# A change to a kernel

A Trainium2 kernel in raw Bass. Each change is traced through the code before it is run; then its result is given, and at the end why.

## The inputs

From the reference program:

~~~python
D_MODEL = 1024
BATCH = 1
SEQ = 1024
DEPTH = 1
DEC_BATCH = 8
DEC_SEQ = 4
PAST_LEN = 8192
PAGE_SIZE = 128
N_META = 16
CHUNK = 64
EPS = 1e-6
SSM_EXPAND = 2
D_INNER = SSM_EXPAND * D_MODEL
SSM_HEAD_DIM = 64
SSM_HEADS = D_INNER // SSM_HEAD_DIM
SSM_GROUPS = 4
SSM_STATE = 128
SSM_CONV = 4
SSM_XBC = D_INNER + 2 * SSM_GROUPS * SSM_STATE
GDN_HEADS = 8
GDN_DK = 128
GDN_DV = 128
GDN_CONV = 4
GDN_QKV = GDN_HEADS * (2 * GDN_DK + GDN_DV)
D_FF = 2816
FFN_CONV = 3
IN_SIZES = (D_INNER, SSM_XBC, SSM_HEADS, GDN_QKV, GDN_HEADS, GDN_HEADS, GDN_HEADS * GDN_DV, D_MODEL, D_MODEL)
IN_DIM = sum(IN_SIZES)
kernel_name = "hybrid_ssd_gdn_convffn_meta_step"
~~~

The reference program's inputs, by name, type and shape:

~~~text
x_prompt: float32 [1, 1024, 1024]
x_sample: float32 [8, 4, 1024]
state_ssm: float32 [1, 8, 32, 64, 128]
state_ssm_conv: float32 [1, 8, 3, 3072]
state_gdn: float32 [1, 8, 8, 128, 128]
state_gdn_conv: float32 [1, 8, 3, 3072]
state_ffn_conv: float32 [1, 8, 2, 2816]
meta_tokens: float32 [16, 1024]
norm_mix_w: float32 [1, 1024]
w_in: float32 [1, 1024, 11312]
ssm_conv_w: float32 [1, 4, 3072]
ssm_conv_b: float32 [1, 3072]
ssm_dt_bias: float32 [1, 32]
ssm_a_log: float32 [1, 32]
ssm_d: float32 [1, 32]
ssm_norm_w: float32 [1, 2048]
gdn_conv_w: float32 [1, 4, 3072]
gdn_dt_bias: float32 [1, 8]
gdn_a_log: float32 [1, 8]
gdn_norm_w: float32 [1, 128]
w_ssm_out: float32 [1, 2048, 1024]
w_gdn_out: float32 [1, 1024, 1024]
w_o: float32 [1, 1024, 1024]
norm_ffn_w: float32 [1, 1024]
w_up: float32 [1, 1024, 5632]
ffn_conv_w: float32 [1, 3, 2816]
ffn_conv_b: float32 [1, 2816]
w_down: float32 [1, 2816, 1024]
norm_f_w: float32 [1024]
~~~

## The kernel

This version passes the check below. Parts that the changes do not touch are left out, as marked.

~~~python
from contextlib import ExitStack, contextmanager
import numpy as np
import concourse.bass as bass
from concourse import mybir
ALU = mybir.AluOpType
ACT = mybir.ActivationFunctionType
AX = mybir.AxisListType.X
F32 = mybir.dt.float32
F32R = mybir.dt.float32r
BF16 = mybir.dt.bfloat16
P = 128
DM = 1024
KD = DM // P
META, SEQ, NB, NT = 16, 1024, 8, 4
TP = META + SEQ
TS = NB * NT
T = TP + TS
C = 104
NC = TP // C
HS, PS, G = 32, 64, 4
HPG = HS // G
HG = 8
H = HS + HG
# ... lines 24 to 32 left out
TT = -(-T // P)
# ... lines 34 to 39 left out
class Event:
    def __init__(self, nc, name, per=1):
        self.sem, self.per = nc.alloc_semaphore(name), per
    def at(self, rnd, k=None):
        return self.per * rnd + (self.per if k is None else k) + 1
    def ahead(self, rnd):
        return self.per * rnd + 1
class Loads:
# ... lines 48 to 50 left out
    def prime(self, eng):
        for s in self.sems:
            eng.sem_inc(s, self.primed)
    def at(self, rnd):
        return 16 * self.dmas * (rnd + 1) + self.primed
    def ahead(self, rnd):
        return 16 * self.dmas * rnd + self.primed
def prime(eng, *events):
    for e in events:
        eng.sem_inc(e.sem, 1)
def bcast(ap, n):
    return ap.unsqueeze(2).to_broadcast([ap.shape[0], ap.shape[1], n])
def bmid(ap, n):
    return ap.unsqueeze(1).to_broadcast([ap.shape[0], n, ap.shape[1]])
# ... lines 65 to 68 left out
def transpose_bank(pe, bank, sources, n, ident):
    for i, s in enumerate(sources):
        ins = pe.transpose(bank[0:s.shape[1], i * n:(i + 1) * n], s, ident[0:n, 0:n])
    return ins
def norm_phase(nc, tag, x, w_in, ones, hi=None, lo=None, out=None, x_in=None, con=None, masks=None):
    with phase(nc) as ctx:
# ... lines 75 to 79 left out
        ps = ctx.enter_context(nc.psum_tensor(f"{tag}_ps", [P, 3, 512], F32))
        if con is not None:
            masks_raw = sb("c_raw", [P, N_MASK])
            made, masks_in = Event(nc, "c_made"), Loads(nc, "c_masks_in", 1)
# ... lines 84 to 204 left out
        ps = ctx.enter_context(nc.psum_tensor("gps", [P, 6, 512], F32))
# ... lines 206 to 270 left out
            act.activation(tab["E"][0:C, :, :], acc[0:C, :, :], ACT.Exp).then_inc(ev["decays_done"].sem, 1)
# ... lines 272 to 286 left out
            dve.memset(tab["naccT"][96:P, :], 1.0).then_inc(ev["ones_set"].sem, 1)
# ... lines 288 to 340 left out
                                     in1=tab["E"][0:C, :, HS:H], op0=ALU.mult, op1=ALU.mult).then_inc(ev["be_done"].sem, 1)
# ... lines 342 to 345 left out
def project_phase(nc, d, hi, lo, scratch, sums, first, sel):
    CT = XT + GT
    UW, UP = 3 + TP + 7 * NB, TP + 7 * NB
    with phase(nc) as ctx:
# ... lines 350 to 357 left out
        ps = ctx.enter_context(nc.psum_tensor("pps", [P, 6, 512], F32))
# ... lines 359 to 361 left out
        def pair(name, per=1):
# ... lines 363 to 504 left out
        def _(pool):
            prime(pool, *old_put, *new_got)
            pool.wait_ge(consts_in.sems[0], consts_in.at(0))
            with pool.Fori(0, CT // 2) as i:
                for u in range(2):
                    pool.wait_ge(tap[u].sem, tap[u].ahead(i))
                    pool.tensor_copy(
                        seqs(U[:, u, :])[:, :, 0:3],
                        old[:, bass.ds(2 * i + u, 1), :].rearrange("p a (b t) -> p (a b) t", t=3)).then_inc(old_put[u].sem, 1)
                    pool.wait_ge(evacuated[u].sem, evacuated[u].at(i))
                    pool.tensor_copy(new[:, bass.ds(2 * i + u, 1), 0:3], U[:, u:u + 1, TP:TP + 3]).then_inc(new_got[u].sem, 1)
                    pool.tensor_copy(
                        new[:, bass.ds(2 * i + u, 1), 3:27].rearrange("p a (b t) -> p (a b) t", t=3),
                        seqs(U[:, u, :])[:, :, 4:7]).then_inc(new_got[u].sem, 1)
def scan_phase(nc, d, tab, con, scratch, mixed, sums, running, chunk0=None):
# ... lines 520 to 526 stand in the diff
    XG, ZG = HPG * PS, NHB * P
    tag = "run" if running else "scan"
    with phase(nc) as ctx:
        sb = allocator(ctx, nc)
        def buf(name, shape, dt=F32):
            return sb(f"{tag}_{name}", shape, dt)
        sel = [con["selT"]] + ([] if running else [buf("sel", [P, H, C], BF16)])
        cd = [buf("chunk0", [P, NSCAN, c])] if running else [chunk0, buf("chunk1", [P, NSCAN, c])]
# ... lines 535 to 543 stand in the diff
        tmp = buf("tmp", [P, XG])
        btok, cbs = buf("btok", [P, G, P]), buf("cb", [P, G, c])
        wg = buf("wg", [P, 2, 4, c])
# ... lines 547 to 550 left out
        S = buf("S", [P, nseq, HG, P])
        if running:
            hb_ = buf("h", [P, HPL, NB, XG])
            cm, km, qm = buf("cm", [P, NB, G, c]), buf("km", [P, NB, HG, c]), buf("qm", [P, NB, HG, c])
            bm, kwm = buf("bm", [P, 2, P]), buf("kwm", [P, 2, NHB, P])
        else:
            h = buf("h", [P, HS, PS])
# ... lines 558 to 578 stand in the diff
        loaded = Loads(nc, f"{tag}_loaded", len(cd))
        sums_in = Loads(nc, f"{tag}_sums_in", len(cd))
        stored = Loads(nc, f"{tag}_stored", len(cd))
        consts_in = Loads(nc, f"{tag}_consts_in", 1, 3)
        state_in, state_out = Loads(nc, f"{tag}_S_in", 1), Loads(nc, f"{tag}_S_out", 1, NB // 2 if running else 1)
# ... lines 584 to 591 stand in the diff
            E("m_x", 4), E("m_B"), E("m_CB"), E("m_sseg", 8), E("m_in", 4), E("m_inter", 4), E("m_h", 4 * nseq),
# ... lines 593 to 604 stand in the diff
        v_xdt, v_wg, v_y1, v_tmp, v_y2, v_h0, v_h1, v_yz, v_yms, v_ys = (
            E("v_xdt", 4), E("v_wg", 8), E("v_y1", 4), E("v_tmp", 4), E("v_y2", 4), E("v_h0", 4),
            E("v_h1", 4 * nseq), E("v_yz", 4), E("v_yms"), E("v_ys", 4))
        v_rq, v_oqs = E("v_rq"), E("v_oqs")
        v_cm, v_km, v_qm = E("v_cm"), E("v_km"), E("v_qm")
        p_y0 = E("p_y0", 4)
        p_kw, p_mat, p_wx, p_bm, p_kwm = E("p_kw"), E("p_mat", 2 * levels), E("p_wx", 4), E("p_bm", 4 * NB), E("p_kwm", 2 * NB)
# ... lines 612 to 622 left out
        def at(tile, t, n=c):
            return tab[tile][0:n, bass.ds(t, 1), :].rearrange("p a m -> p (a m)")
# ... lines 625 to 627 left out
        def _(sp):
# ... lines 629 to 685 left out
            sp.wait_ge(stored.sems[0], stored.at(0 if running else NC // 2 - 1))
# ... lines 687 to 693 stand in the diff
                for k in range(4):
                    ins = pe.transpose(ps[0:c, bk, k * P:(k + 1) * P], cd[place][:, tile + k, :], ident[:, :])
                return ins
            def k_in(u, r):
                pe.wait_ge(loaded.sems[u], 8 * (r - u) + 16 if not running else 16)
                for hb in range(2):
                    turn(u, E_[hb], 32 + 4 * hb).then_inc(m_k.sem, 1)
            def q_sizes(r):
                pe.wait_ge(a_qsq.sem, a_qsq.at(r))
                for hd in range(HG):
                    ins = pe.matmul(ps[0:c, E_[2], hd:hd + 1], qsq[:, hd, :], con["ones"][:, 0:1], start=True, stop=True)
                ins.then_inc(m_qss.sem, 1)
            def turn_out(r):
                for hb in range(2):
# ... lines 708 to 718 stand in the diff
                        free = a_sdec if running else v_wg
                        pe.wait_ge(free.sem, free.at(r, n - 1))
# ... lines 721 to 727 stand in the diff
                        pe.wait_ge(v_h1.sem, v_h1.ahead(r))
# ... lines 729 to 754 left out
                def ssd_rest(g):
# ... lines 756 to 763 left out
                    for b in range(nseq):
# ... lines 765 to 770 left out
                        lhs = bm[0:c, b % 2, :] if running else btok[0:c, g, :]
                        pe.matmul(ps[:, E_[2 - 2 * (b % 2)], :], lhs, wx[0:c, g * HPG:(g + 1) * HPG, :].rearrange(
                            "p h v -> p (h v)"), start=True, stop=True).then_inc(m_h.sem, 1)
                def turn_in(bk, tile):
                    return turn(u, bk, tile)
                def four(bk, hb, w, lhs, rhs):
                    for n in range(NHB):
                        hd = NHB * hb + n
                        l, m = lhs(hd), rhs(hd)
                        ins = pe.matmul(ps[0:l.shape[1], bk, n * w:(n + 1) * w], l, m, start=True, stop=True)
                    return ins
                pe.wait_ge(loaded.sems[u], 8 * (r - u) + 16 if not running else 16)
# ... lines 783 to 789 stand in the diff
                for g in range(G):
                    if first:
                        pe.wait_ge(a_k.sem, a_k.at(r))
                        pe.wait_ge(v_ss.sem, v_ss.at(r))
# ... lines 794 to 799 stand in the diff
                pe.wait_ge(v_xdt.sem, v_xdt.at(r, 2))
                pe.wait_ge(a_x.sem, a_x.at(r, 2))
                for g in range(G):
                    ins = pe.matmul(bank(E_[1], G, c)[0:c, g, :], ch[:, 16 + g, :], ch[:, 20 + g, :],
                                    start=True, stop=True)
                ins.then_inc(m_CB.sem, 1)
# ... lines 806 to 811 stand in the diff
                pe.wait_ge(v_kbn.sem, v_kbn.at(r))
                pe.wait_ge(v_vb.sem, v_vb.at(r))
                for hb in range(2):
                    transpose_bank(pe, ps[:, B[hb], :], [kbn[0:c, NHB * hb + n, :] for n in range(NHB)], c, ident).then_inc(m_kbT.sem, 1)
# ... lines 816 to 822 stand in the diff
                ssd_inside(0)
                if not first:
                    pe.wait_ge(v_on.sem, v_on.ahead(r))
# ... lines 826 to 847 stand in the diff
                        pe.wait_ge(v_wg.sem, v_wg.at(r))
                        k_in(1 - u, r + 1)
# ... lines 850 to 860 stand in the diff
                if running:
# ... lines 862 to 865 left out
                if running:
                    pe.wait_ge(state_in.sems[0], state_in.at(0))
                    pe.wait_ge(v_km.sem, v_km.at(0))
# ... lines 869 to 871 left out
                def with_state(bk, hb, plain, masked):
                    for n in range(NHB):
                        hd = NHB * hb + n
                        for b in range(nseq):
                            ins = pe.matmul(ps[0:c, bk, n * P:(n + 1) * P], masked[:, b, hd, :] if running else plain(hd),
# ... lines 877 to 889 stand in the diff
                    pe.wait_ge(a_vn.sem, a_vn.at(r, hb + 1))
                    four(A[hb], hb, P, lambda n: qkT[0:c, n, :], lambda n: vn[0:c, n, :]).then_inc(m_AV.sem, 1)
                for b in range(nseq):
                    for hb in range(2):
                        n = 2 * b + hb
                        if b == 0:
                            pe.wait_ge(v_o1.sem, v_o1.at(r, hb + 1))
# ... lines 897 to 903 left out
                for g in range(G):
# ... lines 905 to 907 left out
                    if g == 2:
                        pe.wait_ge(v_h1.sem, v_h1.at(r))
                        if not last:
                            pe.wait_ge(v_ss.sem, v_ss.at(r + 1, 1))
                    if g < 2 and not last:
                        pe.wait_ge(a_k.sem, a_k.at(r + 1, g + 1))
                    transpose_bank(pe, ps[:, E_[g], :], [
                        y[0:c, g * HPG + 2 * n:g * HPG + 2 * n + 2, :].rearrange("p h v -> p (h v)")
                        for n in range(4)], c, ident).then_inc(m_yT.sem, 1)
# ... lines 917 to 921 left out
            pe.wait_ge(v_o2.sem, v_o2.at(last_round))
            turn_out(last_round)
# ... lines 924 to 930 stand in the diff
                act.wait_ge(loaded.sems[u], 8 * (r - u) + 16 if not running else 16)
                for hb in range(2):
                    act.wait_ge(m_k.sem, m_k.at(r, hb + 1))
                    act.wait_ge(v_kn.sem, v_kn.ahead(r))
                    act.activation(kraw[0:c, NHB * hb:NHB * hb + NHB, :], bank(E_[hb], NHB, P)[0:c], ACT.Copy).then_inc(a_k.sem, 1)
                act.wait_ge(m_qss.sem, m_qss.ahead(r))
                act.activation(qsq[:, :, :], cd[u][:, 24:32, :], ACT.Square).then_inc(a_qsq.sem, 1)
            def k_squares(r):
                act.wait_ge(a_k.sem, a_k.at(r))
                if not isinstance(r, int) or r:
                    act.wait_ge(m_oT.sem, m_oT.ahead(r - 1))
# ... lines 942 to 953 left out
            def body(t, u, r, first, last):
                ch = cd[u]
                def copy4(out, bk, ev, w):
                    act.activation(out, bank(bk, NHB, w)[0:out.shape[0]], ACT.Copy).then_inc(ev.sem, 1)
                def ssd_decay(g):
                    for half in range(2):
                        n = 2 * g + half
                        act.wait_ge(m_sseg.sem, m_sseg.at(r, n + 1))
# ... lines 962 to 964 left out
                        act.activation(sdec[0:c, half, :, :] if running else seg, seg, ACT.Exp).then_inc(a_sdec.sem, 1)
# ... lines 966 to 976 stand in the diff
                act.wait_ge(m_CB.sem, m_CB.at(r))
                act.wait_ge(v_wg.sem, v_wg.ahead(r))
                act.activation(cbs[0:c, :, :], bank(E_[1], G, c)[0:c], ACT.Copy).then_inc(a_cb.sem, 1)
                ssd_decay(0)
                for hb in range(2):
                    act.wait_ge(m_kT.sem, m_kT.at(r, hb + 1))
                    act.wait_ge(m_KS.sem, m_KS.ahead(r))
                    copy4(kT[:, NHB * hb:NHB * hb + NHB, :], A[hb], a_kT, c)
                for hb in range(2):
                    act.wait_ge(m_kbT.sem, m_kbT.at(r, hb + 1))
                    copy4(kbT[:, NHB * hb:NHB * hb + NHB, :], B[hb], a_kbT, c)
# ... lines 988 to 1004 stand in the diff
                        k_and_q(1 - u, r + 1)
                    if l == 4 and not last:
# ... lines 1007 to 1023 left out
                act.activation(yss[0:c, 3, :], yss[0:c, 2, :], ACT.Exp, scale=-0.5).then_inc(a_yrs.sem, 1)
                if not last:
                    kq_scale(1 - u, r + 1)
                for hb in range(2):
                    act.wait_ge(m_VN.sem, m_VN.at(r, hb + 1))
                    copy4(vn[0:c, NHB * hb:NHB * hb + NHB, :], A[hb], a_vn, P)
                act.wait_ge(a_yrs.sem, a_yrs.at(r))
                for g in range(G):
                    yg = y[0:c, g * HPG:(g + 1) * HPG, :]
                    act.activation(yg, yg, ACT.Copy, scale=yss[0:c, 3, g:g + 1]).then_inc(a_yn.sem, 1)
# ... lines 1034 to 1039 stand in the diff
            kq_scale(0, 0)
            chunks(act, body)
            out_scale(last_round)
# ... lines 1043 to 1051 stand in the diff
                dve.memset(h[:, :, :], 0.0).then_inc(zeroed.sem, 1)
            else:
# ... lines 1054 to 1056 left out
            def heads(hb):
                return slice(NHB * hb, NHB * hb + NHB)
            def kq_sizes(r):
                dve.wait_ge(m_qss.sem, m_qss.at(r))
                dve.tensor_scalar(ss[0:c, 1, :], ps[0:c, E_[2], 0:HG], EPS, None, ALU.add).then_inc(v_ss.sem, 1)
                dve.wait_ge(a_ksq.sem, a_ksq.at(r))
                dve.tensor_reduce(be[0:c, 0, :], sqr[0:c, :, :], AX, ALU.add).then_inc(v_kss.sem, 1)
# ... lines 1064 to 1093 left out
            def body(t, u, r, first, last):
# ... lines 1095 to 1115 left out
                                               bcast(at("E", t)[:, g * HPG:(g + 1) * HPG], PS), ALU.mult).then_inc(v_tmp.sem, 1)
# ... lines 1117 to 1156 left out
                dve.wait_ge(v_kn.sem, v_kn.at(r))
                dve.wait_ge(m_AV.sem, m_AV.ahead(r))
                dve.wait_ge(m_SU.sem, m_SU.ahead(r))
                dve.tensor_tensor(kbn[0:c, :, :], kn[0:c, :, :], bcast(beta, P), ALU.mult).then_inc(v_kbn.sem, 1)
                for hb in range(2):
                    dve.wait_ge(m_v.sem, m_v.at(r, hb + 1))
                    dve.tensor_tensor(vb[0:c, heads(hb), :], bank(B[hb], NHB, P)[0:c],
                                              bcast(beta[:, heads(hb)], P), ALU.mult).then_inc(v_vb.sem, 1)
# ... lines 1165 to 1167 left out
                for hb in range(2):
# ... lines 1169 to 1186 stand in the diff
                if running:
                    dve.wait_ge(a_kT.sem, a_kT.at(0))
                    for b in range(NB):
                        cols = con["seq_cols"][:, b * TS:(b + 1) * TS]
                        ins = dve.tensor_tensor(km[:, b, :, :], kT[:, :, :], bmid(cols, HG), ALU.mult)
# ... lines 1192 to 1213 stand in the diff
                        ssd_group(l + 1)
# ... lines 1215 to 1222 left out
                dve.tensor_scalar(yss[0:c, 1, :], yss[0:c, 0, :], 1.0 / XG, EPS, ALU.mult, ALU.add).then_inc(v_yms.sem, 1)
                for hb in range(2):
                    dve.wait_ge(m_KS.sem, m_KS.at(r, hb + 1))
# ... lines 1226 to 1237 left out
                                              bcast(at("E", t)[:, HS + NHB * hb:HS + NHB * hb + NHB], P), ALU.mult).then_inc(v_o1.sem, 1)
# ... lines 1239 to 1271 left out
        def _(pool):
            prime(pool, p_y0, p_mat, p_wx, p_kw, p_bm, p_kwm)
            pool.wait_ge(consts_in.sems[0], consts_in.at(0))
# ... lines 1275 to 1291 stand in the diff
                    pool.wait_ge(m_h.sem, m_h.ahead(r))
                    hs = slice(g * HPG, (g + 1) * HPG)
                    pool.tensor_tensor(wx[0:c, hs, :], xdt[0:c, hs, :], bcast(at("W", t)[:, hs], PS), ALU.mult).then_inc(p_wx.sem, 1)
                    pool.wait_ge(a_x.sem, a_x.at(r, g + 1))
                    pool.tensor_tensor(y[0:c, hs, :], y[0:c, hs, :], bcast(drow[0:c, hs], PS), ALU.mult).then_inc(p_y0.sem, 1)
                for l in range(levels):
                    mask(l)
                pool.wait_ge(v_kn.sem, v_kn.at(r))
                pool.wait_ge(m_SU.sem, m_SU.ahead(r))
                pool.tensor_tensor(kw[0:c, :, :], kn[0:c, :, :], bcast(at("W", t)[:, HS:H], P), ALU.mult).then_inc(p_kw.sem, 1)
                if running:
# ... lines 1303 to 1307 left out
                            pool.tensor_scalar(bm[0:c, b % 2, :], btok[0:c, g, :], con["seq_rows"][0:c, b:b + 1],
                                                       None, ALU.mult).then_inc(p_bm.sem, 1)
                    pool.wait_ge(p_kw.sem, p_kw.at(0))
                    for n in range(2 * NB):
                        if n >= 2:
                            pool.wait_ge(m_SU.sem, m_SU.at(0, n - 1))
                        hs = slice(NHB * (n % 2), NHB * (n % 2) + NHB)
                        pool.tensor_scalar(kwm[0:c, n % 2, :, :], kw[0:c, hs, :],
                                                    con["seq_rows"][0:c, n // 2:n // 2 + 1], None, ALU.mult).then_inc(p_kwm.sem, 1)
            chunks(pool, body)
class Splitter:
    def __init__(self, nc, sb, tag, source, ku, ahead=2):
# ... lines 1320 to 1351 left out
def deep_phase(nc, tag, source, ku, nu, w_in, groups, gates=None, hi=None, lo=None, x=None):
    CN = NCOL[0][1]
    ng, total, pairs = max(groups) + 1, 3 * KD * nu, KD // 2
    with phase(nc) as ctx:
# ... lines 1356 to 1358 left out
        ahead = nu if nu > 2 else 2 * nu
# ... lines 1360 to 1362 left out
        ps = ctx.enter_context(nc.psum_tensor(f"{tag}_ps", [P, 2 * ng, 512], F32))
        raw_in, sg_in = Loads(nc, f"{tag}_raw_in", nu), Loads(nc, f"{tag}_sg_in", 2)
        y_hi, y_lo = Event(nc, f"{tag}_y_hi"), Event(nc, f"{tag}_y_lo")
        def pair(name, per=1):
# ... lines 1367 to 1496 left out
        ps = ctx.enter_context(nc.psum_tensor("wo_ps", [P, 6, 512], F32))
# ... lines 1498 to 1557 left out
        ps = ctx.enter_context(nc.psum_tensor("u_ps", [P, 6, 512], F32))
# ... lines 1559 to 1664 left out
def tail_phases(nc, d, ones, scratch, mixed):
    ffn = nc.dram_tensor("ffn", [FT, P, T], F32, kind="Internal").ap()
    with ExitStack() as whole:
# ... lines 1668 to 1677 left out
        deep_phase(nc, "down", ffn, FT // 2, 2, d["w_down"], (0, 0), x=x)
# ... lines 1679 to 1696 stand in the diff
        "seq_rows": i // NT == np.arange(NB)[None, :],
    }
    return np.concatenate([np.asarray(m[n], np.float32) for n, _, _ in MASKS], 1)
# ... lines 1700 to 1705 left out
def program(nc, d):
# ... lines 1707 to 1709 left out
    with ExitStack() as whole:
        sb = allocator(whole, nc)
        con = {n: sb(f"c_{n}", [P, c], dt) for n, c, dt in MASKS if n not in GATES_ONLY}
        con["ones"], con["selT"] = sb("c_ones", [P, P]), sb("c_selT", [P, H, C], BF16)
        with ExitStack() as to_scan:
            sb = allocator(to_scan, nc)
            tab = {"E": sb("t_E", [P, NC + 1, H]), "W": sb("t_W", [P, NC + 1, H]), "EL": sb("t_EL", [P, NC + NB, H]),
                   "dt": sb("t_dt", [P, NC + 1, HS]), "beta": sb("t_beta", [P, NC + 1, HG]),
                   "nBE": sb("t_nBE", [P, NC + 1, HG]),
                   "naccT": sb("t_naccT", [P, T], BF16)}
            scanned = to_scan.enter_context(ExitStack())
            with ExitStack() as to_project:
                sb = allocator(to_project, nc)
                hi, lo = sb("h_hi", [P, KD, T], F32R), sb("h_lo", [P, KD, T], F32R)
                with ExitStack() as to_gates:
                    sbg = allocator(to_gates, nc)
                    con.update({n: sbg(f"c_{n}", [P, c], dt) for n, c, dt in MASKS if n in GATES_ONLY})
                    with ExitStack() as for_norm:
                        x = allocator(for_norm, nc)("x_T", [P, KD, T])
                        norm_phase(nc, "mixnorm", x, d["norm_mix"], con["ones"], hi, lo, x_in=d["x"],
                                   con=con, masks=d["masks"])
# ... lines 1731 to 1761 left out
    at = np.cumsum([0, DI, XT * P, HS, GT * P, HG, HG, HG * P, DM, DM])
# ... lines 1763 to 1806 left out
    running = (ssm[None, 1:], xbc_n[3:].reshape(1, NB, 3, XT * P), gdn[None, 1:],
               qkv_n[3:].reshape(1, NB, 3, GT * P), ffn_n[2:].reshape(1, NB, 2, FF))
    return tuple(np.ascontiguousarray(v) for v in (
        y[None, META:TP], y[TP:].reshape(NB, NT, DM), *prompt, *running))
~~~

## The check

Each version is built for the chip and then run in the instruction-level simulator with its race detector on. The run must end, and the outputs must be finite and agree with the reference within bounds. A version can fail by a data race, a semaphore race, a deadlock, NaN or inf, wrong values, a read of memory that it has not written, or a refusal by the build. The simulator fills memory that was never written with NaN and refuses most reads of bytes that still belong to an earlier tile.

## Change 1, to the kernel above

~~~diff
--- before.py
+++ after.py
@@ -520,7 +520,7 @@
     c = TS if running else C
     levels = 2 if running else 7
     lev = con["levels_s" if running else "levels"][:, :].rearrange("p (l i) -> p l i", i=c)
-    late = con["late_s" if running else "late"]
+    late, early = (con[f"{n}_s" if running else n] for n in ("late", "early"))
     nseq = NB if running else 1
     HPL = 3
     NHB = HG // 2
@@ -535,9 +535,11 @@
         kraw, sqr, vb, kn, kbn, kw = (buf(n, [P, HG, P]) for n in ("kraw", "sqr", "vb", "kn", "kbn", "kw"))
         o = kraw if running else buf("o", [P, HG, P])
         vn, res, on = kbn, sqr, sqr
-        qsq, kT, kbT, dec, AT, qkT, T_, TT_, X = (
-            buf(n, [P, HG, c]) for n in ("qsq", "kT", "kbT", "dec", "AT", "qkT", "T", "TT", "X"))
-        mat = buf("mat", [P, 2, HG, c])
+        qsq, kT, kbT, AT, qkT = (buf(n, [P, HG, c]) for n in ("qsq", "kT", "kbT", "AT", "qkT"))
+        dec = buf("dec", [P, 2, 6, c])
+        CW = c if running else P
+        D, X, TL = buf("D", [P, 2, 2, HG // 2, CW]), buf("X", [P, HG // 2, CW]), buf("TL", [P, HG // 2, CW])
+        mat = buf("mat", [P, 2, HG // 2, c])
         ss, rs, lg, be = buf("ss", [P, 3, HG]), buf("rs", [P, 2, 2, HG]), buf("lg", [P, 3, HG]), buf("os", [P, 5, HG])
         ors = buf("ors", [P, HG])
         xdt, wx, y = (buf(n, [P, HS, PS]) for n in ("xdt", "wx", "y"))
@@ -558,21 +560,29 @@
         ps = ctx.enter_context(nc.psum_tensor(f"{tag}_ps", [P, 8, 512], F32))
         def bank(n, m, w):
             return ps[:, n, 0:m * w].rearrange("p (m w) -> p m w", w=w)
-        def cut(ap, l, late_half):
-            s = 2 << l
-            if s == 64:
-                return ap[:, :, 64:c] if late_half else ap[:, :, 0:64]
-            if s == 32 and late_half:
-                return ap[:, :, 32:c]
-            if s == 32:
-                return ap[:, :, 0:96].rearrange("p h (b s) -> p h b s", s=32)[:, :, 0::2, :]
-            whole = ap[:, :, 0:c // (2 * s) * 2 * s].rearrange("p h (b s) -> p h b s", s=2 * s)
-            return whole[:, :, :, s:] if late_half else whole[:, :, :, 0:s]
-        def top(l):
-            return 64 if l == 5 else c
-        def cut_bank(n, l, late_half):
-            return cut(bank(n, NHB, c)[0:c], l, late_half)
+        def both(which, pair, l, m=c):
+            w = 1 << l
+            n = CW if w > 16 else c // (2 * w) * 2 * w
+            t = D[0:m, which, 0, pair, 0:CW]
+            step = HG // 2 * CW
+            return bass.AP(tensor=t.tensor, offset=t.offset, ap=[list(t.ap[0]), [2 * w, n // (2 * w)], [step + w, 2], [1, w]])
+        def both_half(which, hb):
+            t = D[0:c, which, 0, 2 * hb, 0:CW]
+            step = HG // 2 * CW
+            return bass.AP(tensor=t.tensor, offset=t.offset,
+                           ap=[list(t.ap[0]), [CW, 2], [2, c // 2], [step + 1, 2]])
+        def width(l):
+            return CW if l > 3 else c // (4 << l) * (4 << l)
+        def late_columns(ap, l):
+            w = 1 << l
+            return ap[:, w:c] if 2 * w > c else ap[:, 0:c].rearrange("p (m j) -> p m j", j=2 * w)[:, :, w:]
+        def n_late(l):
+            return c - (1 << l) if 2 << l > c else c // 2
         A, B, E_ = (0, 1), (2, 3), (4, 5, 6, 7)
+        def upper(hb):
+            return dec[0:c, hb, :, :].rearrange("p (x y) i -> p x y i", y=2)[:, 0::2, :, :]
+        def halves(ap):
+            return ap.rearrange("p (x y) i -> p x y i", y=2)
         def E(name, per=1):
             return Event(nc, f"{tag}_{name}", per)
         nl = levels - 1
@@ -584,8 +594,10 @@
         h_in, h_out = Loads(nc, f"{tag}_h_in", HPL), Loads(nc, f"{tag}_h_out", HPL)
         zeroed = E("zeroed", 1)
         m_k, m_v, m_qss, m_seg, m_kT, m_kbT = E("m_k", 2), E("m_v", 2), E("m_qss"), E("m_seg", 2), E("m_kT", 2), E("m_kbT", 2)
-        m_G, m_QK, m_T, m_X, m_dT, m_dTT = (E("m_G", 2), E("m_QK", 2), E("m_T", 2), E("m_X", 2 * nl),
-                                            E("m_dT", 2 * (nl - 1)), E("m_dTT", 2 * nl))
+        m_G, m_QK, m_T, m_X, m_dT, m_dTT = (E("m_G", 2), E("m_QK", 2), E("m_T", 2), E("m_X", 4 * nl),
+                                            E("m_dT", 4 * nl), E("m_dTT", 4 * nl))
+        m_segL, a_decL, a_id, a_R = E("m_segL"), E("a_decL"), E("a_id"), E("a_R", 4 * (nl if running else nl - 1))
+        v_C, v_D1, v_D2 = E("v_C", 2), E("v_D1", 2), E("v_D2", 2)
         m_KS, m_VN, m_QS, m_AV, m_SU, m_oT = (E("m_KS", 2), E("m_VN", 2), E("m_QS", 2), E("m_AV", 2),
                                               E("m_SU", 2 * nseq), E("m_oT", 2))
         m_x, m_B, m_CB, m_sseg, m_in, m_inter, m_h, m_z, m_yT = (
@@ -593,12 +605,12 @@
             E("m_z", 4), E("m_yT", 4))
         a_qsq, a_k, a_ksq, a_ln, a_rs, a_kT, a_kbT, a_dec = (
             E("a_qsq"), E("a_k", 2), E("a_ksq"), E("a_ln"), E("a_rs"), E("a_kT", 2), E("a_kbT", 2), E("a_dec", 2))
-        a_T, a_X, a_vn, a_osq, a_oln, a_ors = E("a_T", 2), E("a_X", 2 * nl), E("a_vn", 2), E("a_osq"), E("a_oln"), E("a_ors")
+        a_X, a_vn, a_osq, a_oln, a_ors = E("a_X", 4 * nl), E("a_vn", 2), E("a_osq"), E("a_oln"), E("a_ors")
         a_B, a_cb, a_sdec, a_ysq, a_yln, a_yrs, a_x, a_yn = (E("a_B"), E("a_cb"), E("a_sdec", 8), E("a_ysq", 4), E("a_yln"),
                                                         E("a_yrs"), E("a_x", 4), E("a_yn", 4))
-        v_vb, v_kss, v_ss, v_kn, v_kbn, v_AT, v_qk, v_TT, v_T, v_TTn = (
-            E("v_vb", 2), E("v_kss"), E("v_ss", 2), E("v_kn"), E("v_kbn"), E("v_AT", 2), E("v_qk", 2), E("v_TT", 2),
-            E("v_T", 2 * (nl - 1)), E("v_TTn", 2 * nl))
+        v_vb, v_kss, v_ss, v_kn, v_kbn, v_AT, v_qk, v_T, v_TTn = (
+            E("v_vb", 2), E("v_kss"), E("v_ss", 2), E("v_kn"), E("v_kbn"), E("v_AT", 2), E("v_qk", 2),
+            E("v_T", 4 * nl), E("v_TTn", 4 * nl))
         v_res, v_o1, v_o2, v_S0, v_S1, v_oq, v_oss, v_oms, v_on, v_yg = (
             E("v_res", HG), E("v_o1", 2), E("v_o2", 2), E("v_S0", nseq), E("v_S1", 2 * nseq), E("v_oq"), E("v_oss"),
             E("v_oms"), E("v_on"), E("v_yg", 2))
@@ -687,7 +699,7 @@
             sp.wait_ge(state_out.sems[0], state_out.at(0))
         @block.tensor
         def _(pe):
-            prime(pe, m_sseg, m_inter, m_in, m_h, m_z, m_k, m_x, m_v, m_B, m_CB, m_qss, m_seg, m_kT, m_kbT, m_G,
+            prime(pe, m_sseg, m_inter, m_in, m_h, m_z, m_k, m_x, m_v, m_B, m_CB, m_qss, m_seg, m_segL, m_kT, m_kbT, m_G,
                   m_QK, m_T, m_X, m_dT, m_dTT, m_KS, m_VN, m_QS, m_AV, m_SU, m_yT, m_oT)
             ident = con["ident"]
             def turn(place, bk, tile):
@@ -708,11 +720,12 @@
                     transpose_bank(pe, ps[:, A[hb], :], [on[0:c, NHB * hb + n, :] for n in range(NHB)], c, ident).then_inc(m_oT.sem, 1)
             def body(t, u, r, first, last):
                 ch = cd[u]
-                def decays(bk, head):
+                def decays(bk, heads, hidden):
                     out = ps[0:c, bk, 0:4 * c]
-                    pe.matmul(out, tab["naccT"][0:3 * H + 3, bass.ds(t * C, c)],
-                              sel[u][0:3 * H + 3, head:head + 4, 0:c], start=True, stop=False)
-                    return pe.matmul(out, con["identb"][0:c, 0:c], late[0:c, 0:4 * c], start=False, stop=True)
+                    pe.matmul(out, tab["naccT"][0:3 * H + 3, bass.ds(t * C, c)], heads, start=True, stop=False)
+                    return pe.matmul(out, con["identb"][0:c, 0:c], hidden[0:c, 0:4 * c], start=False, stop=True)
+                def of(head):
+                    return sel[u][0:3 * H + 3, head:head + 4, 0:c]
                 def ssd_decays(g, half):
                     n = 2 * g + half
                     if n >= 2:
@@ -721,7 +734,7 @@
                     else:
                         first = a_cb if half else a_B
                         pe.wait_ge(first.sem, first.at(r))
-                    decays(E_[half], g * HPG + 4 * half).then_inc(m_sseg.sem, 1)
+                    decays(E_[half], of(g * HPG + 4 * half), late).then_inc(m_sseg.sem, 1)
                 def ssd_inter(g):
                     if g:
                         pe.wait_ge(v_yz.sem, v_yz.at(r, g))
@@ -783,7 +796,7 @@
                 pe.wait_ge(sums_in.sems[u], 8 * (r - u) + 16 if not running else 16)
                 pe.wait_ge(v_o2.sem, v_o2.ahead(r))
                 for hb in range(2):
-                    decays(A[hb], HS + NHB * hb).then_inc(m_seg.sem, 1)
+                    decays(A[hb], of(HS + NHB * hb), late).then_inc(m_seg.sem, 1)
                 pe.wait_ge(v_S1.sem, v_S1.ahead(r))
                 for hb in range(2):
                     turn_in(B[hb], 40 + 4 * hb).then_inc(m_v.sem, 1)
@@ -794,6 +807,10 @@
                     else:
                         pe.wait_ge(v_ys.sem, v_ys.at(r - 1, g + 1))
                     turn_in(E_[g], 4 * g).then_inc(m_x.sem, 1)
+                    if g == 1:
+                        pe.wait_ge(a_dec.sem, a_dec.at(r, 1))
+                        decays(A[0], sel[u][0:3 * H + 3, HS:H, 0:c].rearrange("p (x y) i -> p x y i", y=4)[:, :, 2:4, :],
+                               early).then_inc(m_segL.sem, 1)
                 pe.wait_ge(v_xdt.sem, v_xdt.at(r, 1))
                 pe.wait_ge(a_x.sem, a_x.at(r, 1))
                 turn_in(E_[0], 16).then_inc(m_B.sem, 1)
@@ -806,6 +823,7 @@
                 ssd_decays(0, 0)
                 ssd_decays(0, 1)
                 pe.wait_ge(v_kn.sem, v_kn.at(r))
+                pe.wait_ge(a_decL.sem, a_decL.at(r))
                 for hb in range(2):
                     pe.wait_ge(a_dec.sem, a_dec.at(r, hb + 1))
                     transpose_bank(pe, ps[:, A[hb], :], [kn[0:c, NHB * hb + n, :] for n in range(NHB)], c, ident).then_inc(m_kT.sem, 1)
@@ -816,7 +834,7 @@
                 for hb in range(2):
                     pe.wait_ge(a_kT.sem, a_kT.at(r, hb + 1))
                     pe.wait_ge(a_kbT.sem, a_kbT.at(r, hb + 1))
-                    four(B[hb], hb, c, lambda n: kT[:, n, :], lambda n: kbT[:, n, :]).then_inc(m_G.sem, 1)
+                    four(B[hb], hb, c, lambda n: (kT, kbT)[n % 4 // 2][:, n, :], lambda n: (kbT, kT)[n % 4 // 2][:, n, :]).then_inc(m_G.sem, 1)
                 for hb in range(2):
                     four(A[hb], hb, c, lambda n: kT[:, n, :], lambda n: ch[:, 24 + n, :]).then_inc(m_QK.sem, 1)
                 ssd_inter(0)
@@ -826,22 +844,25 @@
                     pe.wait_ge(v_qk.sem, v_qk.at(r))
                     turn_out(r - 1)
                 for hb in range(2):
-                    pe.wait_ge(v_TT.sem, v_TT.at(r, hb + 1))
-                    transpose_bank(pe, ps[:, B[hb], :], [TT_[0:c, NHB * hb + n, :] for n in range(NHB)], c, ident).then_inc(m_T.sem, 1)
+                    pe.wait_ge(p_mat.sem, p_mat.at(r, hb + 1))
+                    pe.wait_ge(v_AT.sem, v_AT.at(r, hb + 1))
+                    transpose_bank(pe, ps[:, B[hb], :], [mat[0:c, 0, 2 * hb + n, :] for n in range(2)], c, ident).then_inc(m_T.sem, 1)
                 ssd_rest(0)
                 pe.wait_ge(v_yg.sem, v_yg.ahead(r))
                 for l in range(nl):
                     g = l + 1 if not running else None
-                    for hb in range(2):
-                        n = 2 * l + hb
-                        pe.wait_ge(p_mat.sem, p_mat.at(r, n + 3))
+                    end = l == nl - 1
+                    for pair in range(4):
+                        hb, x0 = pair // 2, pair % 2 * P
+                        pe.wait_ge(p_mat.sem, p_mat.at(r, 2 * (l + 1) + hb + 1))
                         if l == 0:
                             pe.wait_ge(v_qk.sem, v_qk.at(r, hb + 1))
-                            pe.wait_ge(a_T.sem, a_T.at(r, hb + 1))
+                            pe.wait_ge(v_D1.sem, v_D1.at(r, hb + 1))
                         else:
-                            pe.wait_ge(v_T.sem, v_T.at(r, n - 1))
-                            pe.wait_ge(v_TTn.sem, v_TTn.at(r, n - 1))
-                        four(A[hb], hb, c, lambda n: mat[0:c, (l + 1) % 2, n, :], lambda n: T_[0:c, n, :]).then_inc(m_X.sem, 1)
+                            pe.wait_ge(a_X.sem, a_X.at(r, 4 * (l - 1) + pair + 1))
+                            pe.wait_ge(v_T.sem, v_T.at(r, 4 * (l - 1) + pair + 1))
+                        pe.matmul(ps[0:c, A[hb], x0:x0 + width(l)], mat[0:c, (l + 1) % 2, pair, :],
+                                  both(0, pair, l + 1), start=True, stop=True).then_inc(m_X.sem, 1)
                     if l < 3 and not running:
                         ssd_inter(g)
                     if l == 3 and not last:
@@ -850,11 +871,22 @@
                     if l == 4 and not last:
                         pe.wait_ge(v_h1.sem, v_h1.at(r))
                         q_sizes(r + 1)
-                    for hb in range(2):
-                        pe.wait_ge(a_X.sem, a_X.at(r, 2 * l + hb + 1))
-                        if l < nl - 1:
-                            four(B[hb], hb, c, lambda n: TT_[0:c, n, :], lambda n: X[0:c, n, :]).then_inc(m_dT.sem, 1)
-                        four(A[hb], hb, c, lambda n: X[0:c, n, 0:top(l)], lambda n: TT_[0:c, n, :]).then_inc(m_dTT.sem, 1)
+                    for pair in range(4):
+                        hb, x0 = pair // 2, pair % 2 * P
+                        pe.wait_ge(a_X.sem, a_X.at(r, 4 * l + pair + 1))
+                        if end and not running:
+                            pe.wait_ge(v_TTn.sem, v_TTn.at(r, 4 * (l - 1) + pair + 1))
+                        else:
+                            pe.wait_ge(a_R.sem, a_R.at(r, 4 * l + pair + 1))
+                        m = 64 if end and not running else width(l)
+                        n = n_late(l + 1) if end else width(l)
+                        lhs = D[0:c, 1, 0, pair, 0:64] if end and not running else TL[0:c, pair, 0:m]
+                        pe.matmul(ps[0:m, B[hb], x0:x0 + n], lhs,
+                                  late_columns(X[0:c, pair, :], l + 1) if end else X[0:c, pair, 0:n],
+                                  start=True, stop=True).then_inc(m_dT.sem, 1)
+                        pe.matmul(ps[0:m, A[hb], 2 * P + x0:2 * P + x0 + n], X[0:c, pair, 0:m],
+                                  late_columns(D[0:c, 1, 1, pair, :], l + 1) if end else TL[0:c, pair, 0:n],
+                                  start=True, stop=True).then_inc(m_dTT.sem, 1)
                     if not running and l < 3:
                         ssd_inside(g)
                         ssd_rest(g)
@@ -877,13 +909,12 @@
                                             S[:, b, hd, :], start=(b == 0), stop=(b == nseq - 1))
                     return ins
                 for hb in range(2):
-                    if nl > 1:
-                        pe.wait_ge(v_T.sem, v_T.at(r, 2 * (nl - 1) - 1 + hb))
+                    pe.wait_ge(v_T.sem, v_T.at(r, 4 * (nl - 1) + 2 * hb + 2))
                     with_state(B[hb], hb, lambda n: kT[:, n, :], km if running else None).then_inc(m_KS.sem, 1)
                 for hb in range(2):
                     pe.wait_ge(v_res.sem, v_res.at(r, NHB * (hb + 1)))
-                    pe.wait_ge(v_TTn.sem, v_TTn.at(r, 2 * nl - 1 + hb))
-                    four(A[hb], hb, P, lambda n: TT_[0:c, n, :], lambda n: res[0:c, n, :]).then_inc(m_VN.sem, 1)
+                    pe.wait_ge(v_TTn.sem, v_TTn.at(r, 4 * (nl - 1) + 2 * hb + 2))
+                    four(A[hb], hb, P, lambda n: D[0:c, (1, 0)[n % 4 // 2], 1, 2 * (n // 4) + n % 2, 0:c], lambda n: res[0:c, n, :]).then_inc(m_VN.sem, 1)
                 for hb in range(2):
                     with_state(B[hb], hb, lambda n: ch[:, 24 + n, :], qm if running else None).then_inc(m_QS.sem, 1)
                 for hb in range(2):
@@ -924,7 +955,7 @@
         @block.scalar
         def _(act):
             prime(act, a_sdec, a_qsq, a_ksq, a_B, a_cb, a_ln, a_rs, a_dec, a_ysq, a_yln, a_yrs, a_x, a_yn, a_osq, a_oln,
-                  a_ors, a_k, a_kT, a_kbT, a_T, a_X, a_vn)
+                  a_ors, a_k, a_kT, a_kbT, a_X, a_vn, a_decL, a_id, a_R)
             act.preload_act_table_set("natural_log_exp_and_others")
             act.wait_ge(zeroed.sem, zeroed.at(0))
             def k_and_q(u, r):
@@ -966,11 +997,15 @@
                 for hb in range(2):
                     act.wait_ge(m_seg.sem, m_seg.at(r, hb + 1))
                     act.wait_ge(v_qk.sem, v_qk.ahead(r))
-                    act.activation(dec[0:c, NHB * hb:NHB * hb + NHB, :], bank(A[hb], NHB, c)[0:c], ACT.Exp).then_inc(a_dec.sem, 1)
+                    act.activation(upper(hb), halves(bank(A[hb], NHB, c)[0:c]), ACT.Exp).then_inc(a_dec.sem, 1)
                 for g in range(G):
                     act.wait_ge(v_xdt.sem, v_xdt.at(r, g + 1))
                     act.wait_ge(m_yT.sem, m_yT.ahead(r))
                     act.activation(y[0:c, g * HPG:(g + 1) * HPG, :], bank(E_[g], HPG, PS)[0:c], ACT.Copy).then_inc(a_x.sem, 1)
+                    if g == 1:
+                        act.wait_ge(m_segL.sem, m_segL.at(r))
+                        act.activation(dec[0:c, :, 2:4, :], bank(A[0], NHB, c)[0:c].rearrange("p (x y) i -> p x y i", y=2),
+                                       ACT.Exp, scale=-1.0).then_inc(a_decL.sem, 1)
                 act.wait_ge(m_B.sem, m_B.at(r))
                 act.wait_ge(m_h.sem, m_h.ahead(r))
                 act.activation(btok[0:c, :, :], bank(E_[0], G, P)[0:c], ACT.Copy).then_inc(a_B.sem, 1)
@@ -988,17 +1023,24 @@
                 if not first:
                     out_scale(r - 1)
                 ssd_decay(1)
-                for hb in range(2):
-                    act.wait_ge(m_T.sem, m_T.at(r, hb + 1))
-                    copy4(T_[0:c, NHB * hb:NHB * hb + NHB, :], B[hb], a_T, c)
                 for l in range(nl):
-                    for hb in range(2):
-                        act.wait_ge(m_X.sem, m_X.at(r, 2 * l + hb + 1))
+                    for pair in range(4):
+                        hb, x0, n = pair // 2, pair % 2 * P, width(l)
+                        if l < nl - 1 or running:
+                            if l:
+                                act.wait_ge(v_TTn.sem, v_TTn.at(r, 4 * (l - 1) + pair + 1))
+                            else:
+                                act.wait_ge(v_D2.sem, v_D2.at(r, hb + 1))
+                                act.wait_ge(m_dTT.sem, m_dTT.ahead(r))
+                            w = 2 << l
+                            act.activation(TL[0:c, pair, 0:n].rearrange("p (m h j) -> p m h j", h=2, j=w),
+                                           both(1, pair, l + 1), ACT.Copy).then_inc(a_R.sem, 1)
+                        act.wait_ge(m_X.sem, m_X.at(r, 4 * l + pair + 1))
                         if l:
-                            act.wait_ge(m_dTT.sem, m_dTT.at(r, 2 * l - 1 + hb))
+                            act.wait_ge(m_dTT.sem, m_dTT.at(r, 4 * (l - 1) + pair + 1))
                         else:
                             act.wait_ge(m_dTT.sem, m_dTT.ahead(r))
-                        copy4(X[0:c, NHB * hb:NHB * hb + NHB, :], A[hb], a_X, c)
+                        act.activation(X[0:c, pair, 0:n], ps[0:c, A[hb], x0:x0 + n], ACT.Copy).then_inc(a_X.sem, 1)
                     if not running and l < 2:
                         ssd_decay(l + 2)
                     if l == 3 and not last:
@@ -1034,6 +1076,12 @@
                 act.wait_ge(v_o2.sem, v_o2.at(r))
                 act.wait_ge(m_VN.sem, m_VN.at(r))
                 act.activation(sqr[0:c, :, :], o[0:c, :, :], ACT.Square).then_inc(a_osq.sem, 1)
+                if not last:
+                    identities(r + 1)
+            def identities(r):
+                out = D[0:c, :, :, :, 0:c].rearrange("p a s h i -> p (a s h) i")
+                act.activation(out, bmid(con["ident"][0:c, 0:c], 2 * HG), ACT.Copy).then_inc(a_id.sem, 1)
+            identities(0)
             k_and_q(0, 0)
             k_squares(0)
             kq_log(0)
@@ -1043,9 +1091,10 @@
         @block.vector
         def _(dve):
             prime(dve, zeroed, v_wg, v_tmp, v_y1, v_h0, v_y2, v_h1, v_yz, v_xdt, v_cm, v_qm, v_vb, v_ss,
-                  v_kss, v_kn, v_kbn, v_AT, v_qk, v_TT, v_km, v_T, v_TTn, v_yms, v_res, v_o1, v_S0, v_o2,
+                  v_kss, v_kn, v_kbn, v_AT, v_C, v_D1, v_D2, v_qk, v_km, v_T, v_TTn, v_yms, v_res, v_o1, v_S0, v_o2,
                   v_S1, v_rq, v_oqs, v_oq, v_oss, v_oms, v_on, v_ys, v_yg)
             dve.memset(ss[:, :, :], 1.0)
+            dve.memset(D[:, :, :, :, :], 0.0)
             if not running:
                 dve.tensor_copy(sel[1][0:3 * H, :, :], sel[0][0:3 * H, :, :])
                 dve.memset(S[:, :, :, :], 0.0)
@@ -1169,18 +1218,28 @@
                     dve.wait_ge(a_dec.sem, a_dec.at(r, hb + 1))
                     dve.wait_ge(m_G.sem, m_G.at(r, hb + 1))
                     dve.wait_ge(p_mat.sem, p_mat.ahead(r))
-                    dve.tensor_tensor(AT[0:c, heads(hb), :], bank(B[hb], NHB, c)[0:c], dec[0:c, heads(hb), :],
+                    dve.wait_ge(a_decL.sem, a_decL.at(r))
+                    dve.tensor_tensor(AT[0:c, heads(hb), :], bank(B[hb], NHB, c)[0:c], dec[0:c, hb, 0:4, :],
                                               ALU.mult).then_inc(v_AT.sem, 1)
                 for hb in range(2):
+                    both_heads = AT[0:c, 4 * hb:4 * hb + 2, :]
+                    dve.wait_ge(v_AT.sem, v_AT.at(r, hb + 1))
+                    dve.tensor_tensor(both_heads, both_heads, AT[0:c, 4 * hb + 2:4 * hb + 4, :], ALU.add).then_inc(v_C.sem, 1)
+                for hb in range(2):
                     dve.wait_ge(m_QK.sem, m_QK.at(r, hb + 1))
-                    dve.tensor_tensor(qkT[0:c, heads(hb), :], bank(A[hb], NHB, c)[0:c], dec[0:c, heads(hb), :],
+                    dve.tensor_tensor(halves(qkT[0:c, heads(hb), :]), halves(bank(A[hb], NHB, c)[0:c]), upper(hb),
                                               ALU.mult).then_inc(v_qk.sem, 1)
                 if not first:
                     normalise(r - 1, 1 - u)
+                dve.wait_ge(a_id.sem, a_id.at(r))
+                for hb in range(2):
+                    dve.wait_ge(m_T.sem, m_T.at(r, hb + 1))
+                    dve.tensor_tensor(both_half(0, hb), both_half(0, hb), ps[0:c, B[hb], 0:2 * c].rearrange(
+                        "p (h m j) -> p h m j", h=2, j=2), ALU.subtract).then_inc(v_D1.sem, 1)
                 for hb in range(2):
                     dve.wait_ge(p_mat.sem, p_mat.at(r, hb + 1))
-                    dve.tensor_tensor(TT_[0:c, heads(hb), :], bmid(con["ident"][0:c, 0:c], NHB),
-                                              mat[0:c, 0, heads(hb), :], ALU.subtract).then_inc(v_TT.sem, 1)
+                    dve.tensor_tensor(both_half(1, hb), both_half(1, hb), mat[0:c, 0, 2 * hb:2 * hb + 2, :].rearrange(
+                        "p h (m j) -> p h m j", j=2), ALU.subtract).then_inc(v_D2.sem, 1)
                 if not first:
                     gate_out(r - 1, 1 - u)
                 ssd_group(0)
@@ -1192,22 +1251,27 @@
                     ins.then_inc(v_km.sem, 1)
                 ssd_weights(1)
                 for l in range(nl):
-                    for hb in range(2):
-                        if l < nl - 1:
-                            dve.wait_ge(m_dT.sem, m_dT.at(r, 2 * l + hb + 1))
+                    end, w = l == nl - 1, 2 << l
+                    for pair in range(4):
+                        hb, x0 = pair // 2, pair % 2 * P
+                        m = 64 if end and not running else min(c, width(l))
+                        n = n_late(l + 1) if end else width(l)
+                        for which, made, bk, y0, done, start in (
+                                (0, m_dT, B[hb], x0, v_T, v_D1), (1, m_dTT, A[hb], 2 * P + x0, v_TTn, v_D2)):
+                            dve.wait_ge(made.sem, made.at(r, 4 * l + pair + 1))
                             if l:
-                                dve.wait_ge(v_T.sem, v_T.at(r, 2 * l - 1 + hb))
+                                dve.wait_ge(done.sem, done.at(r, 4 * (l - 1) + pair + 1))
                             else:
-                                dve.wait_ge(a_T.sem, a_T.at(r))
-                            T_cut = cut(T_[0:c, heads(hb), :], l, False)
-                            dve.tensor_tensor(T_cut, T_cut, cut_bank(B[hb], l, False), ALU.subtract).then_inc(v_T.sem, 1)
-                        dve.wait_ge(m_dTT.sem, m_dTT.at(r, 2 * l + hb + 1))
-                        if l:
-                            dve.wait_ge(v_TTn.sem, v_TTn.at(r, 2 * l - 1 + hb))
-                        else:
-                            dve.wait_ge(v_TT.sem, v_TT.at(r))
-                        TT_cut = cut(TT_[0:top(l), heads(hb), :], l, True)
-                        dve.tensor_tensor(TT_cut, TT_cut, cut_bank(A[hb], l, True)[0:top(l)], ALU.subtract).then_inc(v_TTn.sem, 1)
+                                dve.wait_ge(start.sem, start.at(r, hb + 1))
+                            change = ps[0:m, bk, y0:y0 + n]
+                            if end:
+                                to = late_columns(D[0:m, which, 1, pair, :], l + 1)
+                                if running:
+                                    change = change.rearrange("p (m j) -> p m j", j=w)
+                            else:
+                                to = both(which, pair, l + 1, m)
+                                change = change.rearrange("p (m h j) -> p m h j", h=2, j=w)
+                            dve.tensor_tensor(to, to, change, ALU.subtract).then_inc(done.sem, 1)
                     if l == 4 and not last:
                         kq_sizes(r + 1)
                     if not running and l < 3:
@@ -1275,17 +1339,18 @@
             def body(t, u, r, first, last):
                 def mask(l):
                     for hb in range(2):
-                        hs = slice(NHB * hb, NHB * hb + NHB)
+                        hs = slice(2 * hb, 2 * hb + 2)
                         if l == 0:
-                            pool.wait_ge(v_AT.sem, v_AT.at(r, hb + 1))
+                            pool.wait_ge(v_C.sem, v_C.at(r, hb + 1))
                             pool.wait_ge(m_X.sem, m_X.ahead(r))
                         elif l == 1:
                             pool.wait_ge(m_X.sem, m_X.ahead(r))
                         elif l == 2:
-                            pool.wait_ge(v_TT.sem, v_TT.at(r, hb + 1))
+                            pool.wait_ge(v_D1.sem, v_D1.at(r, hb + 1))
+                            pool.wait_ge(v_D2.sem, v_D2.at(r, hb + 1))
                         else:
-                            pool.wait_ge(m_X.sem, m_X.at(r, 2 * (l - 3) + hb + 1))
-                        pool.tensor_tensor(mat[0:c, l % 2, hs, :], AT[0:c, hs, :], bmid(lev[0:c, l, :], NHB),
+                            pool.wait_ge(m_X.sem, m_X.at(r, 4 * (l - 3) + 2 * hb + 2))
+                        pool.tensor_tensor(mat[0:c, l % 2, hs, :], AT[0:c, 4 * hb:4 * hb + 2, :], bmid(lev[0:c, l, :], 2),
                                                     ALU.mult).then_inc(p_mat.sem, 1)
                 for g in range(G):
                     pool.wait_ge(v_xdt.sem, v_xdt.at(r, g + 1))
@@ -1679,18 +1744,19 @@
         norm_phase(nc, "lastnorm", x, d["norm_f"], ones, out=d["y"])
 MASKS = (("ident", P, F32), ("tri", C, F32), ("tri_s", TS, F32), ("same", TS, F32), ("seq_wide", NB * P, F32),
          ("identb", P, BF16), ("late", 4 * C, BF16), ("late_s", 4 * TS, BF16), ("levels", 7 * C, BF16),
-         ("levels_s", 2 * TS, BF16), ("seq_cols", NB * TS, F32), ("seq_rows", NB, F32))
+         ("levels_s", 2 * TS, BF16), ("early", 4 * C, BF16), ("early_s", 4 * TS, BF16), ("seq_cols", NB * TS, F32), ("seq_rows", NB, F32))
 N_MASK = sum(n for _, n, _ in MASKS)
 GATES_ONLY = ("tri", "tri_s", "same", "seq_wide")
 def masks_of_shapes():
     i, j = np.arange(P)[:, None], np.arange(P)[None, :]
     seq = i // NT == j // NT
-    level = [(i // (2 * s) == j // (2 * s)) & (i % (2 * s) < s) & (j % (2 * s) >= s) for s in (1, 2, 4, 8, 16, 32, 64)]
+    level = [(i // (2 * s) == j // (2 * s)) & (i // s != j // s) for s in (1, 2, 4, 8, 16, 32, 64)]
     owner = np.arange(TS)[None, :] // NT
     m = {
         "ident": i == j, "tri": (i <= j)[:, :C], "tri_s": ((i <= j) & seq)[:, :TS], "same": seq[:, :TS],
         "seq_wide": np.repeat(i // NT == np.arange(NB)[None, :], P, axis=1), "identb": i == j,
         "late": np.tile(((j < i) * -1e30)[:, :C], (1, 4)), "late_s": np.tile(((~seq | (j < i)) * -1e30)[:, :TS], (1, 4)),
+        "early": np.tile(((j > i) * 1e30)[:, :C], (1, 4)), "early_s": np.tile(((~seq | (j > i)) * 1e30)[:, :TS], (1, 4)),
         "levels": np.concatenate([x[:, :C] for x in level], 1),
         "levels_s": np.concatenate([x[:, :TS] for x in level[:2]], 1),
         "seq_cols": np.concatenate([np.repeat(owner == b, P, axis=0) for b in range(NB)], 1),
~~~

### Trace

1. Hunks in diff order.
- Mask `early` is chosen; `dec` becomes [P,2,6,c]; T, TT give way to `D` [P,2,2,4,CW]; `X`, `TL`, `mat` hold four pairs.
- Helpers `both`, `both_half`, `width`, `late_columns`, `n_late`, `upper`, `halves` replace `cut`.
- Events: `m_X`, `m_dT`, `m_dTT`, `a_X`, `v_T`, `v_TTn` count 4 per level; `m_segL`, `a_decL`, `a_id`, `a_R`, `v_C`, `v_D1`, `v_D2` are new; `a_T`, `v_TT` go.
- PE: an extra decay in A[0], mixed operands in `m_G`, transposes of `mat`, then a per-pair loop using parts of banks A[hb] and B[hb].
- ACT: `a_decL`, `TL` copies, per-pair `X` copies, `identities`.
- DVE: memset of `D`, the fold `v_C`, `v_D1`, `v_D2`, per-pair updates.
- Pool: masks two slots per half. Masks: two-sided levels, `early`, `early_s`.

2. Space. Scan: the old dec, T, TT, X and mat take 4*3328+6656 = 19968 bytes. The new dec 4992, D 8192, X and TL 4096, mat 3328 make 20608. Growth is 640, plus 832+256 for masks, which is small. Some buffers lie in left-out lines, so no total is formed.

3. Is `early` right in sign? Where j>i the bank holds +1e30, and `ACT.Exp, scale=-1.0` gives 0. Elsewhere -seg reverses the upper decay, as a lower triangle needs. `sel[...][:, :, 2:4, :]` takes heads 2,3 and 6,7, landing in `dec[0:c, :, 2:4, :]`. `upper` takes slots 0,1,4,5, which suit heads 0..3 of `qkT`. Values agree.

4. Is A[0] safe for the extra decay? PE waits `a_dec.at(r, 1)`, the read of A[0]; the kT transposes wait `a_decL.at(r)`. ACT needs `v_xdt` for g=1, which rests on `m_x`, issued earlier. No cycle arises.

5. What do `m_G` and the fold give? Slots 0,1 hold k·kb upper, slots 2,3 kb·k lower. DVE waits `v_AT` and adds them; Pool waits `v_C`. Both diagonals survive, but the level masks `i // s != j // s` drop them. One matrix carries U of head n and L of head n+2.

6. Addressing. The s stride in D is 4*CW, and `step = HG // 2 * CW` equals it. `both` takes even blocks from s=0 (lower) and odd blocks from s=1 (upper). Scan widths are 104, 104, 96, 96, 128, 128; the pads 104..127 are zero from `dve.memset(D...)`. The unpaired tail 96..103 at l=2,3 has no level entry. The last addressed element is step+n-1, inside the tile.

7. Middle trip, l=2. X = matᵀ·both(0) gives L_n·a in odd rows and the transposed product for n+2 in even rows. TLᵀ·X updates which=0, Xᵀ·TL updates which=1, each on its own columns. At l=5, `n_late(6)` is 40 and m is 64, agreeing with `late_columns(..., 6)`. Running: n=16, m=32, j=2. VN reads `(1, 0)[n % 4 // 2]` with s=1, the upper inverse of each head. The algebra is sound.

8. Identity order. `identities(0)` raises `a_id` from 1 to 2, which is at(0). The next waits `m_VN.at(r)`, and PE waited for the final `v_T` and `v_TTn` before VN. The memset of D precedes the scan branch's memset of h, which carries `zeroed`; DVE is strict FIFO, and ACT waits `zeroed.at(0)`. The running branch's increment is in left-out lines.

9. Buffer reuse. `mat` slot 0 is rewritten at level 2 after `v_D1` and `v_D2`; later levels wait `m_X` of level l-3, the reader of that slot. `TL` is rewritten after `v_TTn` of the previous level, hence after both matmuls. `X` waits `m_dTT`. D[1] is read by ACT before `a_R`, and DVE writes it after `m_dTT`. No byte range is left open here.

10. Do banks stay private? At l=0, pair 0 writes `ps[0:c, A[0], 0:104]` and increments `m_X`. Pair 1 has hb=0, so its waits `p_mat.at(r, 3)`, `v_qk.at(r, 1)` and `v_D1.at(r, 1)` were all met by pair 0. It writes A[0] columns 128..231 at once. ACT, released by `m_X.at(r, 1)`, reads A[0] columns 0..103. Is pair 1's write ordered with this read? The `a_X` wait for l=0 stands only in the later loop, before `m_dT`. Nothing orders them.

11. Are disjoint columns enough? The Trainium skill's PSUM page states that a TensorE write and a ScalarE read of one bank and quadrant at once raise PSUM_COLLISION, disjoint columns included, and return wrong data. Both cover partitions 0..103. Bank-wise this is a conflict, even though no byte is shared.

12. More of the kind. In the second loop, pair 0 waits only `a_X.at(r, 1)` and writes A[0] columns 256..359 while ACT may read pair 1 at 128..231. DVE reads of pair 0 in B[0] face PE's pair 1 `m_dT` in B[0] at 128. ACT reads X in A[0] while DVE may read 256.. there. The removed code filled a bank with `four(...)` under one increment, and `m_dTT` waited for `a_X` of that whole half, so one engine owned A[hb] at a time.

13. Deadlock once more. DVE runs `normalise(r - 1)` before waiting `m_T`, and PE runs `turn_out(r - 1)` before `m_T`; Pool's first four masks need only `v_C` and the past round. Counts 4*nl agree on all sides. No circular wait appears in the printed lines.

14. Weighing. Values, space, byte ordering and waits all hold in the printed lines. The one fault found is banks A[hb] and B[hb] shared by PE, ACT and DVE without order, met first at l=0, pair 1. A detector that judges by bank should report it; one that judges by bytes alone would let the version pass. The forecast is a PSUM bank conflict, with that doubt left open.

Verdict before the run: it fails with a data race (chance of passing: 40 in 100).

### Result

The version failed with a data race.

~~~text
PsumBankConflict: PSUM bank conflict (core 0): Activation READ(scan_ps) and the earlier PE WRITE(scan_ps) both use PSUM bank 0, partitions 0-31, and nothing orders them: the earlier instruction is PE instruction #6562 and engine Activation is only synchronized with PE instructions through #6561.
Prior Instruction I-2005 :  PE Matmult wait:S[scan_v_D1]>=2 out=[dt.float32@scan_ps_set+128:[[4096, 104], [1, 104]]] in=[dt.float32@scan_D_set+128:[[2048, 104], [4, 26], [514, 2], [1, 2]], dt.float32@scan_mat_set+520:[[832, 104], [1, 104]]] start_tensor_calc=True stop_tensor_calc=True tile_size=(128, 128) tile_position=(0, 0)  update:S[scan_m_X]++1
Current Instruction I-4383 : ACT Activation wait:S[scan_m_dTT]>=1 out=[dt.float32@scan_X_set:[[512, 104], [1, 104]]] in=[dt.float32@scan_ps_set:[[4096, 104], [1, 104]], 0, 1, 0] func=ActivationFunctionType.Copy  update:S[scan_a_X]++1
~~~

## Trying a fix

Steps 10 to 12 found this. PE instruction #6562, I-2005, is pair 1's `m_X` matmul at `scan_ps+128`; Activation I-4383 copies pair 0 at `scan_ps` and is synchronized only through #6561. One bank per pair, with ordered turns, mends step 12's cases too.

~~~diff
--- before.py
+++ after.py
@@ -854,13 +854,14 @@
                     end = l == nl - 1
                     for pair in range(4):
-                        hb, x0 = pair // 2, pair % 2 * P
+                        hb = pair // 2
                         pe.wait_ge(p_mat.sem, p_mat.at(r, 2 * (l + 1) + hb + 1))
                         if l == 0:
-                            pe.wait_ge(v_qk.sem, v_qk.at(r, hb + 1))
+                            pe.wait_ge(v_qk.sem, v_qk.at(r))
                             pe.wait_ge(v_D1.sem, v_D1.at(r, hb + 1))
                         else:
                             pe.wait_ge(a_X.sem, a_X.at(r, 4 * (l - 1) + pair + 1))
                             pe.wait_ge(v_T.sem, v_T.at(r, 4 * (l - 1) + pair + 1))
-                        pe.matmul(ps[0:c, A[hb], x0:x0 + width(l)], mat[0:c, (l + 1) % 2, pair, :],
+                            pe.wait_ge(v_TTn.sem, v_TTn.at(r, 4 * (l - 1) + pair + 1))
+                        pe.matmul(ps[0:c, (A + B)[pair], 0:width(l)], mat[0:c, (l + 1) % 2, pair, :],
                                   both(0, pair, l + 1), start=True, stop=True).then_inc(m_X.sem, 1)
                     if l < 3 and not running:
@@ -873,5 +874,4 @@
                         q_sizes(r + 1)
                     for pair in range(4):
-                        hb, x0 = pair // 2, pair % 2 * P
                         pe.wait_ge(a_X.sem, a_X.at(r, 4 * l + pair + 1))
                         if end and not running:
@@ -882,8 +882,8 @@
                         n = n_late(l + 1) if end else width(l)
                         lhs = D[0:c, 1, 0, pair, 0:64] if end and not running else TL[0:c, pair, 0:m]
-                        pe.matmul(ps[0:m, B[hb], x0:x0 + n], lhs,
+                        pe.matmul(ps[0:m, (A + B)[pair], P:P + n], lhs,
                                   late_columns(X[0:c, pair, :], l + 1) if end else X[0:c, pair, 0:n],
                                   start=True, stop=True).then_inc(m_dT.sem, 1)
-                        pe.matmul(ps[0:m, A[hb], 2 * P + x0:2 * P + x0 + n], X[0:c, pair, 0:m],
+                        pe.matmul(ps[0:m, (A + B)[pair], 2 * P:2 * P + n], X[0:c, pair, 0:m],
                                   late_columns(D[0:c, 1, 1, pair, :], l + 1) if end else TL[0:c, pair, 0:n],
                                   start=True, stop=True).then_inc(m_dTT.sem, 1)
@@ -910,5 +910,6 @@
                     return ins
                 for hb in range(2):
-                    pe.wait_ge(v_T.sem, v_T.at(r, 4 * (nl - 1) + 2 * hb + 2))
+                    pe.wait_ge(v_T.sem, v_T.at(r, 4 * (nl - 1) + hb + 3))
+                    pe.wait_ge(v_TTn.sem, v_TTn.at(r, 4 * (nl - 1) + hb + 3))
                     with_state(B[hb], hb, lambda n: kT[:, n, :], km if running else None).then_inc(m_KS.sem, 1)
                 for hb in range(2):
@@ -1026,5 +1027,5 @@
                 for l in range(nl):
                     for pair in range(4):
-                        hb, x0, n = pair // 2, pair % 2 * P, width(l)
+                        hb, n = pair // 2, width(l)
                         if l < nl - 1 or running:
                             if l:
@@ -1041,5 +1042,5 @@
                         else:
                             act.wait_ge(m_dTT.sem, m_dTT.ahead(r))
-                        act.activation(X[0:c, pair, 0:n], ps[0:c, A[hb], x0:x0 + n], ACT.Copy).then_inc(a_X.sem, 1)
+                        act.activation(X[0:c, pair, 0:n], ps[0:c, (A + B)[pair], 0:n], ACT.Copy).then_inc(a_X.sem, 1)
                     if not running and l < 2:
                         ssd_decay(l + 2)
@@ -1254,9 +1255,10 @@
                     end, w = l == nl - 1, 2 << l
                     for pair in range(4):
-                        hb, x0 = pair // 2, pair % 2 * P
+                        hb = pair // 2
                         m = 64 if end and not running else min(c, width(l))
                         n = n_late(l + 1) if end else width(l)
+                        dve.wait_ge(m_dTT.sem, m_dTT.at(r, 4 * l + pair + 1))
                         for which, made, bk, y0, done, start in (
-                                (0, m_dT, B[hb], x0, v_T, v_D1), (1, m_dTT, A[hb], 2 * P + x0, v_TTn, v_D2)):
+                                (0, m_dT, (A + B)[pair], P, v_T, v_D1), (1, m_dTT, (A + B)[pair], 2 * P, v_TTn, v_D2)):
                             dve.wait_ge(made.sem, made.at(r, 4 * l + pair + 1))
                             if l:
~~~

Each bank now passes from `m_X` to `a_X`, both products, `m_dTT`, then `v_TTn` before the next `m_X`. Three 128-column parts fit its 512. The `v_qk`, `v_D1` and final `v_TTn` waits cover entry and exit. Every new wait needs only work already issued, so no cycle appears. A fault in left-out running lines or a later value error remains possible, but the ordering should hold. Chance of passing: 77 in 100.

The patched version passed the check.

The run bears out the repair in the simulator; the patched version was not run on a chip. It cures the fault: the four pairs keep their own increments, each in one bank. DVE's first update gives up its overlap with the second product, and the next `m_X` also waits for `v_TTn`. The `m_dT` wait and the last `v_T` wait are now implied by others. After the first round, the `v_qk` wait does not cover the transposes of `turn_out(r - 1)`, which fill banks A[0] and A[1] after it; there the entry of pairs 0 and 1 rests on the older `v_yg.ahead(r)` wait, whose increments stand in left-out lines. No run tested a hunk alone.

## Why change 1 failed

The rule comes from the message and from the PSUM page of the Trainium skill: accesses by two engines to one bank and quadrant must be ordered, even on disjoint columns. On a chip, where the two overlap in time, that page reports PSUM_COLLISION and mostly wrong read data. Before the change, `four(...)` raised `m_X` only after its last matmul, and the next fill waited for `v_TTn`, so PE, ACT and DVE took turns.

The trace in hindsight. The forecast was right, and steps 10 to 12 decided it. One phrase is inexact: step 12 says that pair 0 of the second loop waits only `a_X.at(r, 1)`, but at l=0 it also waits `a_R.at(r, 1)`. ACT raises that before it raises `a_X` for pair 0, so it adds no order and the conflict stands. The result settles the doubt of step 14: the checker judges by bank. The further conflicts of step 12 were not reached by the failing run; the patched version gives each pair its own bank with ordered turns. Step 8 leaves the running branch's increment of `zeroed` to left-out lines, and step 2 forms no space total; the patched version passed the check with both unchanged.

To carry over. When one batched PSUM fill with a single increment is split into finer pieces with an increment each, check for each bank and quadrant, not each column range, that the next piece's matmul and the other engines' accesses to earlier pieces there are ordered, one way or the other.
